# A change to a kernel

A Trainium2 kernel in raw Bass. Each change is traced through the code before it is run; then its result is given, and at the end why.

## The inputs

From the reference program:

~~~python
D_MODEL = 1024
BATCH = 1
SEQ = 128
DEPTH = 2
DEC_BATCH = 1
DEC_SEQ = 256
PAST_LEN = 128
GRID_W = 64
N_MIXERS = 2
N_CONV_LAYERS = (DEPTH + 1) // 2
N_DN_LAYERS = DEPTH // 2
D_FF = 2816
CONV_WIDTH = 31
DN_HEADS = 8
DN_DK = 128
DN_DV = 128
DN_QK = DN_HEADS * DN_DK
DN_VD = DN_HEADS * DN_DV
DN_PROJ = 2 * DN_QK + 2 * DN_VD + 4 * DN_HEADS
DN_SHORT_CONV = 3
DN_CHUNK = 64
N_MOD = 9
DEEPNORM_ALPHA = (2.0 * DEPTH) ** 0.25
DEEPNORM_BETA = (8.0 * DEPTH) ** -0.25
LN_EPS = 1e-5
kernel_name = "hybrid_conv_deltanet_flow_step"
_drawn_inputs = setup_inputs
def setup_inputs(seed: int = 0) -> dict:
    key = jax.random.key(seed)
    ks = jax.random.split(key, 32)
    f32 = jnp.float32
    nrm = lambda i, shape, s: jax.random.normal(ks[i], shape, f32) * s
    d = D_MODEL
    dt = jnp.exp(jax.random.uniform(ks[24], (N_DN_LAYERS, 2, DN_HEADS), f32, np.log(1e-3), np.log(1e-1)))
    return {
        "x_prompt": nrm(0, (BATCH, SEQ, d), 1.0),
        "x_sample": nrm(1, (DEC_BATCH, DEC_SEQ, d), 1.0),
        "state_delta": nrm(2, (DEC_BATCH, N_DN_LAYERS, 2, DN_HEADS, DN_DK, DN_DV), 0.3),
        "c": nrm(3, (DEC_BATCH, d), 1.0),
        "c_ctx": nrm(4, (d,), 1.0),
        "w_mod": nrm(5, (DEPTH, d, N_MOD * d), 0.5 * d ** -0.5),
        "b_mod": nrm(6, (DEPTH, N_MOD * d), 0.02),
        "ln_g": 1.0 + nrm(7, (DEPTH, 3, d), 0.02),
        "ln_b": nrm(8, (DEPTH, 3, d), 0.02),
        "ffn_w_in": nrm(9, (DEPTH, 2, d, 2 * D_FF), d ** -0.5),
        "ffn_w_out": nrm(10, (DEPTH, 2, D_FF, d), DEEPNORM_BETA * D_FF ** -0.5),
        "cv_w1": nrm(11, (N_CONV_LAYERS, d, 2 * d), d ** -0.5),
        "cv_b1": nrm(12, (N_CONV_LAYERS, 2 * d), 0.02),
        "cv_dw": nrm(13, (N_CONV_LAYERS, CONV_WIDTH, d), CONV_WIDTH ** -0.5),
        "cv_dwb": nrm(14, (N_CONV_LAYERS, d), 0.02),
        "cv_ln_g": 1.0 + nrm(15, (N_CONV_LAYERS, d), 0.02),
        "cv_ln_b": nrm(16, (N_CONV_LAYERS, d), 0.02),
        "cv_w2": nrm(17, (N_CONV_LAYERS, d, d), DEEPNORM_BETA * d ** -0.5),
        "cv_b2": nrm(18, (N_CONV_LAYERS, d), 0.02),
        "dn_w_in": nrm(19, (N_DN_LAYERS, d, DN_PROJ), d ** -0.5),
        "dn_conv": nrm(20, (N_DN_LAYERS, DN_SHORT_CONV, 2 * DN_QK + DN_VD), DN_SHORT_CONV ** -0.5),
        "dn_a_log": jnp.log(jax.random.uniform(ks[21], (N_DN_LAYERS, 2, DN_HEADS), f32, 1.0, 16.0)),
        "dn_dt_bias": jnp.log(jnp.expm1(dt)),
        "dn_norm_g": 1.0 + nrm(22, (N_DN_LAYERS, DN_DV), 0.02),
        "dn_w_out": nrm(23, (N_DN_LAYERS, DN_VD, d), DEEPNORM_BETA * DN_VD ** -0.5),
    }
def setup_inputs(seed=0):
    import zlib
    import numpy as np
    out = dict(_drawn_inputs(seed))
    spreads = {}
    factors = {'cv_b1': 8.0,
     'cv_dwb': 8.0,
     'cv_ln_g': 31.196,
     'cv_ln_b': 30.938,
     'cv_b2': 8.0,
     'dn_norm_g': 58.929}
    for name, (base, spread) in spreads.items():
        noise = np.random.default_rng([zlib.crc32(name.encode()), seed]).standard_normal(out[name].shape)
        drawn = base * np.exp(spread * noise) if base else spread * noise
        out[name] = __import__('jax').numpy.asarray(drawn.astype(out[name].dtype))
    for name, factor in factors.items():
        out[name] = (out[name] * factor).astype(out[name].dtype)
    return out
~~~

## The kernel

This version passes the check below. Parts that the changes do not touch are left out, as marked.

~~~python
import numpy as np
import concourse.bass as bass
from concourse import mybir
F32 = mybir.dt.float32
F32R = mybir.dt.float32r
ACT = mybir.ActivationFunctionType
ALU = mybir.AluOpType
ds = bass.ds
P = 128
D = 1024
KC = D // P
DEPTH = 2
DFF = 2816
FC = DFF // P
TP, TS = 128, 256
T = TP + TS
NT = T // P
GW = 64
TAPS = 31
H = 8
ALPHA = (2.0 * DEPTH) ** 0.25
LN_EPS = 1e-5
GROUPS = ((0, 0, TP), (1, TP, T))
RING = 4
DN_BLOCKS = 32
UNITS = (2 * FC + 3 * KC, 2 * KC + KC, 2 * FC + 3 * KC, 2 * FC + 3 * KC, DN_BLOCKS + KC, 2 * FC + 3 * KC)
UNIT0 = tuple(sum(UNITS[:s]) for s in range(6))
FFN_THIRDS = ((0, 8), (8, 15), (15, 22))
COL_BMOD = (0, P)
COL_LNG, COL_LNB = 72, P + 72
COL_DW = 2 * P
# ... lines 32 to 34 left out
MOD_FIRST = 2
MOD_BESIDE_IN = {0: 5, 2: 5}
MOD_BESIDE_OUT = {0: 2, 2: 2, 3: 2}
MOD_COLS = 32
MW = D // 4
def program(nc, x_prompt, x_sample, state_delta, c, c_ctx, w_mod, b_mod, ln_g, ln_b, ffn_w_in, ffn_w_out,
# ... lines 41 to 45 left out
    with ctx:
        def sb(name, shape, dt=F32, where=ctx):
# ... lines 48 to 54 stand in the diff
        h_full = sb("h_full", [P, 4, T])
        w_raw = sb("w_raw", [P, RING, 8, P])
        w_hi = sb("w_hi", [P, RING, 8, P], F32R)
        w_lo = sb("w_lo", [P, RING, 8, P], F32R)
        mod = sb("mod", [P, DEPTH * 72, 2])
        scale1 = sb("scale1", [P, KC, 2])
        h_scale = sb("h_scale", [P, KC, 2])
        h_shift = sb("h_shift", [P, KC, 2])
        gate = sb("gate", [P, KC, 2])
        params = sb("params", [P, 5 * P])
        cond = sb("cond", [P, KC, MOD_COLS])
        ident = sb("ident", [P, P])
# ... lines 67 to 73 stand in the diff
        with ExitStack() as region:
# ... lines 75 to 100 left out
            conv = sb("conv", [P, KC, T], F32, region)
# ... lines 102 to 134 left out
            carrier = sb("carrier", [P, 14], F32, region)
# ... lines 136 to 142 stand in the diff
        inv = h_full[:, 0:2, :].rearrange("p d (t c) -> p d t c", c=P)
        inv_t = h_full[:, 2:4, :].rearrange("p d (t c) -> p d t c", c=P)
        SCAN = ((0, 1, 2), (0, 2, 1))
        LEVELS = 7
        def every_other(ap, n, side):
            if len(ap.shape) == 2:
                return ap.rearrange("p (a s c) -> p a s c", s=2, c=1 << n)[:, :, side]
# ... lines 150 to 155 stand in the diff
            return bank[2 + d] if k != 1 else bank[d]
# ... lines 157 to 160 left out
        table_out = sem("table_out")
# ... lines 162 to 164 left out
        w_lo_ready = sem("w_lo_ready")
        unit_used = sem("unit_used")
        mod_in = [sem(f"mod_in{n}") for n in range(4)]
        mod_used = sem("mod_used")
        mod_copied = sem("mod_copied")
# ... lines 170 to 173 left out
        act_ready = sem("act_ready")
# ... lines 175 to 183 stand in the diff
        sum_v = sem("sum_v")
# ... lines 185 to 187 left out
        normed = sem("normed")
        folded = sem("folded")
        x_ready = sem("x_ready")
        h_ready = sem("h_ready")
        h_hi_ready = sem("h_hi_ready")
        h_lo_ready = sem("h_lo_ready")
# ... lines 194 to 249 left out
        glu_ready = sem("glu_ready")
# ... lines 251 to 256 left out
        conv_mean = sem("conv_mean")
# ... lines 258 to 267 left out
        def norm_of(s):
            return s + (s > 0)
        PE_CHUNK = KC // 2 - 1
# ... lines 271 to 273 left out
        ROW_BESIDE_GLU = 8
# ... lines 275 to 280 stand in the diff
        LAST_UNIT = UNIT0[stages - 1] + UNITS[stages - 1]
        def mod_col(s):
            return 72 * (s // 3) + 24 * (s % 3)
# ... lines 284 to 287 left out
        mod_in_chunk = [MOD_FIRST + sum(MOD_BESIDE_IN.get(k, 0) + MOD_BESIDE_OUT.get(k, 0) for k in range(s)) for s in range(6)]
# ... lines 289 to 401 left out
        def _(pool):
            pool.memset(ident[:, :], 0.0).then_inc(consts, 1)
            pool.wait_ge(consts, 1)
            pool.memset(mean_w[:, :], 1.0 / D).then_inc(consts, 1)
            pool.wait_ge(consts, 2)
            pool.memset(eps[:, :], LN_EPS).then_inc(consts, 1)
            pool.wait_ge(consts, 3)
            pool.memset(table[96:P, 0:2, :], 0.0).then_inc(consts, 1)
# ... lines 410 to 417 stand in the diff
                for o in range(KC):
                    pool.wait_ge(h_hi_ready, KC * k + o + 1)
                    pool.tensor_tensor(h_lo[:, o], h_full[:, o % 4], h_hi[:, o].bitcast(F32), ALU.subtract).then_inc(h_lo_ready, 1)
            def sum_squares(norm):
                for j, (a, b) in enumerate(ADDS):
                    if j < 2:
                        pool.wait_ge(squared, KC * norm + 2 * j + 2)
# ... lines 425 to 430 stand in the diff
                    for tap in range(1, TAPS):
                        n = (TAPS - 1) * o + tap - 1
                        pool.wait_ge(row_tap, n + o + 2)
# ... lines 434 to 440 stand in the diff
            def delta_on_pool():
                done = [0]
                def each(instruction):
                    done[0] += 1
# ... lines 445 to 495 left out
            for s in range(stages):
                if s == 1:
                    pool.wait_ge(mean_ready, s)
                    pool.memset(glu_seq[:, :, :], 0.0).then_inc(pads_ready, 1)
# ... lines 500 to 519 stand in the diff
        def _(act):
            def upper_w(u, slot, lap):
                if not (isinstance(u, int) and u < RING):
                    act.wait_ge(unit_used, u - RING + 1)
                act.wait_ge(w_in[slot], lap * 16)
                act.activation(w_hi[:, slot], w_raw[:, slot], ACT.Copy).then_inc(w_hi_ready, 1)
            def upper_h(k, o):
                act.wait_ge(h_ready, KC * k + o + 1)
                act.activation(h_hi[:, o], h_full[:, o % 4], ACT.Copy).then_inc(h_hi_ready, 1)
            def squares(norm, src):
                for o in range(KC):
                    act.wait_ge(centred, KC * norm + o + 1)
# ... lines 532 to 537 stand in the diff
                        upper_w(u0 + 4 * i + j + RING, j, i + (u0 // RING + 2))
# ... lines 539 to 622 left out
                act.activation(qk_norm[0:H, :], bank[4][0:H, 0:T], ACT.Sqrt, scale=1.0 / P, bias=eps[0:H, :]).then_inc(o_norm_ready, 1)
                for o in range(KC):
                    act.wait_ge(o_gated, H + o + 1)
# ... lines 626 to 633 stand in the diff
            for j in range(2):
                upper_w(j, j, 1)
# ... lines 636 to 639 left out
            for s in range(stages):
                u0 = UNIT0[s]
                if is_ffn[s]:
                    f0 = FC * ffns[s]
                    with act.Fori(0, FC // 2) as i:
                        for q in range(2):
                            act.wait_ge(unit_used, u0 + 4 * i + 2 * q + 2)
                            act.activation(silu_g[:, q], bank[2 + q][:, 0:T], ACT.Silu).then_inc(silu_ready, 1)
                            act.wait_ge(act_ready, f0 + 2 * i + q + 2)
# ... lines 649 to 662 stand in the diff
                        src = glu_row[:, o, :, tap:tap + GW]
                        w = params[:, COL_DW + tap * KC + o:COL_DW + tap * KC + o + 1]
                        if tap == 0:
                            act.wait_ge(glu_ready, o + 2)
# ... lines 667 to 682 left out
                    for tap in range(TAPS):
                        if tap >= 4:
                            act.wait_ge(diag_used, tap - 3)
                        act.activation(diag[:, tap % 4], ident[:, :], ACT.Copy,
                                       scale=params[:, COL_DW + tap * KC + PE_CHUNK:COL_DW + tap * KC + PE_CHUNK + 1]).then_inc(diag_ready, 1)
# ... lines 688 to 690 left out
# ... lines 691 to 697 stand in the diff
                            act.wait_ge(conv_lo, o - 3)
                        act.activation(conv_full[:, o % 4], conv[:, o], ACT.Silu, scale=params[:, COL_CLNG + o:COL_CLNG + o + 1],
                                       bias=params[:, COL_CLNB + o:COL_CLNB + o + 1]).then_inc(conv_act, 1)
                        act.wait_ge(conv_act, o + 1)
                        act.activation(h_hi[:, o], conv_full[:, o % 4], ACT.Copy).then_inc(conv_hi, 1)
                    for o in range(KC):
                        u = u0 + 2 * KC + o
                        act.wait_ge(unit_used, u + 1)
                        if o >= 2:
# ... lines 707 to 724 stand in the diff
                dve.wait_ge(w_hi_ready, u + 1)
                dve.tensor_tensor(w_lo[:, slot], w_raw[:, slot], w_hi[:, slot].bitcast(F32), ALU.subtract).then_inc(w_lo_ready, 1)
# ... lines 727 to 747 left out
            def modulate(k, o, src, scale, shift):
                if KC * k + o >= 4:
                    dve.wait_ge(h_lo_ready, KC * k + o - 3)
                for g, a, b in GROUPS:
# ... lines 752 to 757 stand in the diff
                    dve.tensor_tensor(src[:, o], src[:, o], mean_ps[:, 0:T], ALU.subtract).then_inc(centred, 1)
                for j, (a, b) in enumerate(ADDS):
                    if j < 2:
                        dve.wait_ge(squared, KC * norm + 2 * j + 6)
                    else:
                        dve.wait_ge(sum_v, 3 * norm + 2)
                    dve.tensor_tensor(squares_at[4 + a], squares_at[4 + a], squares_at[4 + b], ALU.add).then_inc(sum_v, 1)
                if meanwhile is not None:
                    meanwhile()
                dve.wait_ge(dev_ready, norm + 1)
                dve.reciprocal(rstd[:, :], rstd[:, :]).then_inc(rstd_ready, 1)
                dve.wait_ge(rstd_ready, norm + 1)
            def conv_on_vector(u0):
# ... lines 771 to 812 left out
                for o in range(KC):
                    glu(o)
                    for j in range(V_BESIDE_GLU):
                        tap_step(*V_TAPS[V_BESIDE_GLU * o + j])
                        if j in (4, 9):
                            u = u0 + 2 * o + (j == 9) + RING
# ... lines 819 to 825 stand in the diff
                with dve.Fori(0, 3 * H // 4) as i:
                    for j in range(4):
                        dve.wait_ge(unit_used, u0 + 4 * i + j + 1)
# ... lines 829 to 968 left out
            for n, started in enumerate((act_ready, r_ready, glu_ready)):
                dve.memset(begun[:, n:n + 1], 0.0).then_inc(started, 1)
            for t in range(5):
                dve.wait_ge(turned, t + 1)
# ... lines 973 to 979 stand in the diff
                copy_mod(g, 0)
                store_mod(g, 0)
# ... lines 982 to 988 stand in the diff
                u0 = UNIT0[s]
                if is_ffn[s]:
                    f0 = FC * ffns[s]
                    def in_pair(pair, beside=None):
                        for q in range(2):
                            if q and beside is not None:
                                copy_mod(mod_in_chunk[s], beside)
                            dve.wait_ge(silu_ready, f0 + 2 * pair + q + 1)
                            dve.tensor_tensor(act_full[:, q], silu_g[:, q], bank[q][:, 0:T], ALU.mult).then_inc(act_ready, 1)
                            dve.wait_ge(act_hi_ready, f0 + 2 * pair + q + 1)
                            dve.tensor_tensor(act_lo[:, ds(2 * pair + q, 1)], act_full[:, ds(q, 1)],
                                              act_hi[:, ds(2 * pair + q, 1)].bitcast(F32), ALU.subtract).then_inc(act_lo_ready, 1)
                            for j in range(2):
                                lower_w(u0 + 4 * pair + 2 * q + j + RING, 2 * q + j)
# ... lines 1003 to 1014 left out
                elif s == 4:
                    delta_on_vector(u0)
                dve.wait_ge(mod_ready, 3 * s + 3)
# ... lines 1018 to 1030 stand in the diff
                        for q in range(12):
                            if q % 3 == 2:
                                add_gated(unit_used, v0 + 12 * i + q + 1, 4 * i + q // 3, bank[(q // 3) % 2])
# ... lines 1034 to 1046 left out
                elif s == 4:
                    for o in range(KC):
                        add_gated(unit_used, u0 + DN_BLOCKS + o + 1, o, bank[2 + o % 2])
# ... lines 1050 to 1072 stand in the diff
                dve.tensor_copy(x_rows[:, t, 512 * half:512 * half + 512], bank[n % 4][:, :]).then_inc(rows_ready, 1)
        @block.tensor
        def _(pe):
# ... lines 1076 to 1079 left out
            def unit(u, slot, ps, hi, lo, chunks, first=True, last=True):
                pe.wait_ge(w_lo_ready, u + 1)
                for n, k in enumerate(chunks):
                    mm = split_product(ps, slot, n, hi[:, k], lo[:, k], first and n == 0, last and n == len(chunks) - 1)
                mm.then_inc(unit_used, 1)
            def units_of_input(u, slots, ready, count):
                pe.wait_ge(w_lo_ready, u + 2)
                for k in range(KC):
                    pe.wait_ge(ready, count + k + 1)
                    for slot, ps in slots:
# ... lines 1090 to 1095 stand in the diff
            def variance(norm):
                for o in range(KC):
                    pe.wait_ge(squared, KC * norm + o + 1)
                    keep_warm(1)
                for j, done in enumerate((sum_g, sum_v)):
                    pe.wait_ge(done, 3 * norm + 3)
                    mm = pe.matmul(var_ps[:, 0:T], mean_w[:, :], squares_at[4 * j], start=(j == 0), stop=(j == 1))
                mm.then_inc(var_added, 1)
                keep_warm(2)
                pe.wait_ge(dev_ready, norm + 1)
                keep_warm(10)
                pe.wait_ge(rstd_ready, norm + 1)
                keep_warm(10)
# ... lines 1109 to 1116 left out
            def turn_mod(g0, i):
                if not (isinstance(i, int) and g0 + i == 0):
                    pe.wait_ge(mod_ready, i + g0)
                pe.wait_ge(mod_copied, i + g0 + 1)
                for e in range(2):
# ... lines 1122 to 1133 stand in the diff
                        pe.wait_ge(v_stored, b - 1)
                    for t in range(NT):
                        mm = pe.transpose(bank[6 + b % 2][:, t * P:(t + 1) * P], v_silu[:, b % 2, t * P:(t + 1) * P], ident[:, :])
                    mm.then_inc(v_turned, 1)
# ... lines 1138 to 1282 left out
                for h in range(H):
                    if h >= 2:
                        pe.wait_ge(o_gated, H + h - 1)
                    pe.matmul(bank[h % 2][:, 0:T], ident[0:H, h:h + 1].to_broadcast([H, P]), qk_norm[0:H, :],
                              start=True, stop=True).then_inc(o_spread, 1)
                units_of_input(u0 + DN_BLOCKS, ((0, bank[2]), (1, bank[3])), o_lo, 0)
# ... lines 1289 to 1294 stand in the diff
                pe.wait_ge(table_in[t], 16 * loads[t])
                if t == 4:
                    pe.wait_ge(table_out, 1)
                pe.transpose(bank[t % 4][:, 0:P], table[:, t, :], ident[:, :]).then_inc(turned, 1)
# ... lines 1299 to 1308 left out
            for g in range(MOD_FIRST):
                for k in range(KC):
                    mod_slice(g, 0, k)
                turn_mod(g, 0)
            for s in range(stages):
# ... lines 1314 to 1347 stand in the diff
                                mod_slice(mod_out_chunk[s], i, k)
# ... lines 1349 to 1362 stand in the diff
                        first, final = tap == 0, tap == TAPS - 1
                        pe.matmul(bank[6][:, 0:TP], diag[:, tap % 4], glu_seq[:, PE_CHUNK, tap:tap + TP], start=first, stop=final)
                        pe.matmul(bank[7][:, 0:TS].rearrange("p (g w) -> p g w", w=GW), diag[:, tap % 4], glu_row[:, PE_CHUNK, :, tap:tap + GW],
                                  start=first, stop=final).then_inc(diag_used, 1)
                    order = [o for o in range(KC - 1) if o != PE_CHUNK] + [PE_CHUNK, KC - 1]
                    for n, o in enumerate(order):
                        if o == PE_CHUNK:
                            pe.wait_ge(tap_p, 2)
                        else:
                            if n == KC - 1:
                                keep_warm(8)
                            pe.wait_ge(tap_v, v_taps_done(o))
                        if o < PE_CHUNK:
# ... lines 1376 to 1382 stand in the diff
                        if o == 0:
# ... lines 1384 to 1403 stand in the diff
        'dn_w_in', 'dn_conv', 'dn_a_log', 'dn_dt_bias', 'dn_norm_g', 'dn_w_out']
# ... lines 1405 to 1419 left out
~~~

## The check

Each version is built for the chip and then run in the instruction-level simulator with its race detector on. The run must end, and the outputs must be finite and agree with the reference within bounds. A version can fail by a data race, a semaphore race, a deadlock, NaN or inf, wrong values, a read of memory that it has not written, or a refusal by the build. The simulator fills memory that was never written with NaN and refuses most reads of bytes that still belong to an earlier tile.

## Change 1, to the kernel above

~~~diff
--- before.py
+++ after.py
@@ -48,7 +48,7 @@
             return where.enter_context(nc.sbuf_tensor(name, shape, dt))
         def sem(name):
             return ctx.enter_context(nc.semaphore(name))
-        x = sb("x", [P, KC, T])
+        z = sb("z", [P, KC, T])
         r = sb("r", [P, KC, T])
         h_hi = sb("h_hi", [P, KC, T], F32R)
         h_lo = sb("h_lo", [P, KC, T], F32R)
@@ -67,7 +67,11 @@
         mean_w = sb("mean_w", [P, P])
         eps = sb("eps", [P, 1])
         begun = sb("begun", [P, 4])
-        r_sum = sb("r_sum", [P, T])
+        rest_sum = sb("rest_sum", [P, T])
+        resid_g = sb("resid_g", [P, DEPTH * 3 * KC])
+        resid_b = sb("resid_b", [P, DEPTH * 3 * KC])
+        tok_mean, tok_mean2, tok_var, tok_dev, tok_rstd, tok_shift = (
+            sb(n, [P, NT]) for n in ("tok_mean", "tok_mean2", "tok_var", "tok_dev", "tok_rstd", "tok_shift"))
         square = sb("square", [P, 4, T])
         k_head = sb("k_head", [P, T])
         rstd = sb("rstd", [P, T])
@@ -136,7 +140,7 @@
         mod_rows = square[:, 0, 0:MW]
         lin = step_p[:, :, :, :].rearrange("p d t c -> p d (t c)")
         v_silu = v_beta[:, :, :, :].rearrange("p d t c -> p d (t c)")
-        z = r
+        half_sum, half_mean = k_head, rstd
         decay = square[:, 0:2, :].rearrange("p d (t c) -> p d t c", c=P)
         q_decay = square[:, 2:4, :]
         q_head = rstd
@@ -150,6 +154,8 @@
             return ap.rearrange("p t (a s c) -> p t a s c", s=2, c=1 << n)[:, :, :, side]
         bank = [ctx.enter_context(nc.psum_tensor(f"bank{n}", [P, 512], F32)) for n in range(8)]
         mean_ps, var_ps = bank[4], bank[5]
+        half_ps, sum_ps, sq_ps = bank[4], bank[5], bank[4]
+        rstd_ps, shift_ps = bank[5], bank[4]
         mod_ps = bank[6][:, 0:MW]
         mod_turned_ps = bank[7][:, 0:2 * P]
         def u_bank(k, d):
@@ -175,9 +181,23 @@
         act_hi_ready = sem("act_hi_ready")
         act_lo_ready = sem("act_lo_ready")
         r_ready = sem("r_ready")
-        r_scaled = sem("r_scaled")
-        r_summed = sem("r_summed")
+        resid_ready = sem("resid_ready")
+        resid_consts = sem("resid_consts")
+        half_summed = sem("half_summed")
+        half_mean_ready = sem("half_mean_ready")
+        half_mean_stored = sem("half_mean_stored")
+        lowered = sem("lowered")
+        shifted = sem("shifted")
+        sq_ready = sem("sq_ready")
+        sq_summed = sem("sq_summed")
+        rest_summed = sem("rest_summed")
         mean_ready = sem("mean_ready")
+        sq_added = sem("sq_added")
+        tok_step = sem("tok_step")
+        tok_dev_ready = sem("tok_dev_ready")
+        rstd_spread = sem("rstd_spread")
+        shift_spread = sem("shift_spread")
+        scaled = sem("scaled")
         centred = sem("centred")
         squared = sem("squared")
         sum_g = sem("sum_g")
@@ -275,6 +295,13 @@
         def v_taps_done(o):
             return (TAPS + 1) * (o + 1 - (o > PE_CHUNK)) + (2 * GR - 1) * max(0, o + 1 - KC // 2)
         squares_at = [square[:, n] for n in range(4)] + [h_full[:, n] for n in range(4)]
+        CENTRED = (4, 0, 1, 5, 2, 3, 6, 7)
+        centred_at = [squares_at[n] for n in (1, 2, 3, 4, 5, 6, 7, 2)]
+        def wait_centred(engine, s, o):
+            if o < 4:
+                engine.wait_ge(shifted, 4 * s + o + 1)
+            else:
+                engine.wait_ge(r_ready, KC * s + o + 2)
         ADDS = ((0, 1), (2, 3), (0, 2))
         DN_CONSTS = 15 + 6 * LEVELS
         GATE_A_BETA = 5
@@ -410,8 +437,6 @@
             pool.wait_ge(consts, 4)
             pool.memset(cond[:, :, :], 0.0).then_inc(consts, 1)
             pool.wait_ge(consts, 5)
-            pool.memset(r_sum[:, :], 0.0).then_inc(r_summed, 1)
-            pool.wait_ge(r_summed, 1)
             pool.affine_select(out=ident[:, :], in_=ident[:, :], compare_op=ALU.not_equal, fill=1.0, base=0,
                                pattern=[[-1, P]], channel_multiplier=1).then_inc(consts, 1)
             def lower_h(k):
@@ -425,6 +450,30 @@
                     else:
                         pool.wait_ge(sum_g, 3 * norm + 2)
                     pool.tensor_tensor(squares_at[a], squares_at[a], squares_at[b], ALU.add).then_inc(sum_g, 1)
+            def residual(k):
+                for o in range(KC):
+                    if k == 0:
+                        pool.wait_ge(h_ready, o + 1)
+                        pool.tensor_scalar(r[:, o], r[:, o], ALPHA, 0.0, ALU.mult, ALU.add).then_inc(resid_ready, 1)
+                    else:
+                        n = (k - 1) * KC + o
+                        pool.tensor_scalar(r[:, o], r[:, o], resid_g[:, n:n + 1], resid_b[:, n:n + 1],
+                                           ALU.mult, ALU.add).then_inc(resid_ready, 1)
+            def sums(s):
+                for o in range(3):
+                    pool.wait_ge(r_ready, KC * s + o + 3)
+                    if o:
+                        pool.wait_ge(half_summed, 3 * s + o)
+                    pool.tensor_tensor(half_sum[:, :], half_sum[:, :] if o else r[:, 0], r[:, o + 1], ALU.add).then_inc(half_summed, 1)
+                for n in range(1, KC - 1):
+                    pool.wait_ge(sq_ready, KC * s + n + 1)
+                    if n > 1:
+                        pool.wait_ge(sq_summed, 6 * s + n - 1)
+                    pool.tensor_tensor(centred_at[0], centred_at[0], centred_at[n], ALU.add).then_inc(sq_summed, 1)
+                    if n == 4:
+                        pool.tensor_tensor(rest_sum[:, :], r[:, 4], r[:, 5], ALU.add).then_inc(rest_summed, 1)
+                pool.wait_ge(rest_summed, 2 * s + 1)
+                pool.tensor_tensor(rest_sum[:, :], rest_sum[:, :], r[:, 6], ALU.add).then_inc(rest_summed, 1)
             def conv_on_pool():
                 for o in range(PE_CHUNK):
                     out = conv[:, o, TP:T].rearrange("p (g w) -> p g w", w=GW)
@@ -434,7 +483,7 @@
                         if n:
                             pool.wait_ge(tap_g, n)
                         pool.tensor_tensor(out, out, row_prod[:, n % 4], ALU.add).then_inc(tap_g, 1)
-                sum_squares(1)
+                sum_squares(0)
                 for o in range(KC):
                     pool.wait_ge(conv_hi, o + 1)
                     pool.tensor_tensor(h_lo[:, o], conv_full[:, o % 4], h_hi[:, o].bitcast(F32), ALU.subtract).then_inc(conv_lo, 1)
@@ -500,20 +549,17 @@
                     pool.wait_ge(pads_ready, 1)
                     pool.memset(glu_row[:, :, :, :], 0.0).then_inc(pads_ready, 1)
                     pool.wait_ge(pads_ready, 2)
-                if s:
-                    pool.wait_ge(mean_ready, s)
-                    pool.memset(r_sum[:, :], 0.0).then_inc(r_summed, 1)
+                if s == 0:
+                    pool.wait_ge(table_out, 2)
+                    pool.tensor_scalar(resid_g[:, :], params[:, COL_LNG:COL_LNG + DEPTH * 3 * KC], ALPHA, 0.0, ALU.mult, ALU.add).then_inc(resid_consts, 1)
+                    pool.tensor_scalar(resid_b[:, :], params[:, COL_LNB:COL_LNB + DEPTH * 3 * KC], ALPHA, 0.0, ALU.mult, ALU.add).then_inc(resid_consts, 1)
+                    pool.wait_ge(resid_consts, 2)
+                residual(s)
                 if s == 4:
                     delta_on_pool()
-                pool.wait_ge(x_ready, KC * (s + 1))
-                pool.tensor_scalar(r[:, :, :], x[:, :, :], ALPHA, 0.0, ALU.mult, ALU.add).then_inc(r_scaled, 1)
                 if s == 1:
                     conv_on_pool()
-                for o in range(KC - 1):
-                    pool.wait_ge(r_ready, KC * s + o + 2)
-                    pool.wait_ge(r_summed, KC * s + o + 1)
-                    pool.tensor_tensor(r_sum[:, :], r_sum[:, :], r[:, o], ALU.add).then_inc(r_summed, 1)
-                sum_squares(norm_of(s))
+                sums(s)
                 if s + 1 < stages:
                     lower_h(s + 1)
         @block.scalar
@@ -532,6 +578,21 @@
                     act.activation(squares_at[o], src[:, o], ACT.Square).then_inc(squared, 1)
                 act.wait_ge(var_added, norm + 1)
                 act.activation(rstd[:, :], var_ps[:, 0:T], ACT.Sqrt, bias=eps[:, :]).then_inc(dev_ready, 1)
+            def centred_squares(s, a, b):
+                for n in range(a, b):
+                    wait_centred(act, s, CENTRED[n])
+                    if n == KC - 1:
+                        act.wait_ge(sq_summed, 6 * s + 1)
+                    act.activation(centred_at[n], r[:, CENTRED[n]], ACT.Square).then_inc(sq_ready, 1)
+            def sqrt_table():
+                act.activation(begun[:, 2:3], eps[:, :], ACT.Sqrt)
+            def modulate(k, o):
+                if o >= 4 or k:
+                    act.wait_ge(h_lo_ready, KC * k + o - 3)
+                act.wait_ge(normed, KC * (k - 1) + o + 1)
+                for g, a, b in GROUPS:
+                    last = act.activation(h_full[:, o % 4, a:b], r[:, o, a:b], ACT.Identity, scale=h_scale[:, o, g:g + 1], bias=h_shift[:, o, g:g + 1])
+                last.then_inc(h_ready, 1)
             def delta_on_scalar(u0):
                 with act.Fori(0, 2 * H // 4) as i:
                     for j in range(4):
@@ -626,8 +687,16 @@
                     act.activation(h_hi[:, o], h_full[:, o % 4], ACT.Copy).then_inc(o_hi, 1)
                 for o in range(KC):
                     u = u0 + DN_BLOCKS + o + RING
+                    if o == KC - 1:
+                        centred_squares(4, 6, 7)
+                        sqrt_table()
+                        centred_squares(4, 7, 8)
                     if u < LAST_UNIT:
                         upper_w(u, o % RING, u // RING + 1)
+                    if o == 5:
+                        centred_squares(4, 0, 3)
+                    if o == 6:
+                        centred_squares(4, 3, 6)
             act.wait_ge(table_out, 5)
             act.activation(cond[:, :, 0], params[:, COL_CCTX:COL_CCTX + KC], ACT.Silu).then_inc(cond_ready, 1)
             act.activation(cond[:, :, 1], params[:, COL_C:COL_C + KC], ACT.Silu).then_inc(cond_ready, 1)
@@ -649,14 +718,15 @@
                             act.activation(act_hi[:, ds(2 * i + q, 1)], act_full[:, ds(q, 1)], ACT.Copy).then_inc(act_hi_ready, 1)
                             for j in range(2):
                                 upper_w(u0 + 4 * i + 2 * q + j + RING, 2 * q + j, i + (u0 // RING + 2))
-                    if s == stages - 1:
-                        for q in range(3 * KC - RING):
+                    for q in range(3 * KC):
+                        if q == 3 * KC - 1:
+                            sqrt_table()
+                            centred_squares(s, 7, 8)
+                        if s < stages - 1 or q < 3 * KC - RING:
                             upper_w(u0 + 2 * FC + q + RING, q % RING, (u0 + 2 * FC + q) // RING + 2)
-                    else:
-                        with act.Fori(0, 2) as i:
-                            for q in range(12):
-                                upper_w(u0 + 2 * FC + 12 * i + q + RING, q % RING,
-                                        i * 3 + ((u0 + 2 * FC + q) // RING + 2))
+                        if q in (15, 18, 21):
+                            n = {15: 0, 18: 3, 21: 6}[q]
+                            centred_squares(s, n, min(n + 3, 7))
                 elif s == 1:
                     def row_product(o, tap):
                         n = (TAPS - 1) * o + tap - 1
@@ -691,7 +761,7 @@
                     for ps, a, b in ((bank[6], 0, TP), (bank[7], TP, T)):
                         act.activation(conv[:, PE_CHUNK, a:b], ps[:, 0:b - a], ACT.Identity,
                                        bias=params[:, COL_DWB + PE_CHUNK:COL_DWB + PE_CHUNK + 1]).then_inc(tap_p, 1)
-                    squares(1, conv)
+                    squares(0, conv)
                     for o in range(KC):
                         act.wait_ge(conv_normed, o + 1)
                         if o >= 4:
@@ -707,18 +777,31 @@
                             act.wait_ge(r_ready, KC * s + o)
                         act.activation(y_biased[:, o % 2], bank[o % 2][:, 0:T], ACT.Identity,
                                        bias=params[:, COL_B2 + o:COL_B2 + o + 1]).then_inc(y_ready, 1)
+                        if o == KC - 1:
+                            centred_squares(s, 6, 7)
+                            sqrt_table()
+                            centred_squares(s, 7, 8)
+                        if o in (5, 6):
+                            centred_squares(s, 3 * o - 15, 3 * o - 12)
                         if u + RING < LAST_UNIT:
                             upper_w(u + RING, o % RING, (u + RING) // RING + 1)
                 elif s == 4:
                     delta_on_scalar(u0)
-                squares(norm_of(s), r)
-                for o in range(KC):
-                    act.wait_ge(normed, KC * s + o + 1)
-                    n = (s // 3 * 3 + s % 3) * KC + o
-                    act.activation(x[:, o], r[:, o], ACT.Identity, scale=params[:, COL_LNG + n:COL_LNG + n + 1],
-                                   bias=params[:, COL_LNB + n:COL_LNB + n + 1]).then_inc(x_ready, 1)
-                    if s + 1 < stages:
+                act.wait_ge(tok_step, 5 * s + 3)
+                act.activation(tok_dev[:, :], tok_var[:, :], ACT.Sqrt, bias=eps[:, :]).then_inc(tok_dev_ready, 1)
+                if s + 1 < stages:
+                    act.wait_ge(folded, 3 * s + 3)
+                    modulate(s + 1, 0)
+                    for o in range(KC):
+                        if o + 1 < KC:
+                            modulate(s + 1, o + 1)
                         upper_h(s + 1, o)
+                else:
+                    for o in range(KC):
+                        act.wait_ge(normed, KC * s + o + 1)
+                        n = s * KC + o
+                        act.activation(r[:, o], r[:, o], ACT.Identity, scale=params[:, COL_LNG + n:COL_LNG + n + 1],
+                                       bias=params[:, COL_LNB + n:COL_LNB + n + 1]).then_inc(x_ready, 1)
         @block.vector
         def _(dve):
             def lower_w(u, slot):
@@ -752,6 +835,51 @@
                     last = dve.tensor_scalar(h_full[:, o % 4, a:b], src[:, o, a:b], scale[:, o, g:g + 1],
                                              shift[:, o, g:g + 1], ALU.mult, ALU.add)
                 last.then_inc(h_ready, 1)
+            def take_half_mean(s):
+                dve.wait_ge(half_mean_ready, s + 1)
+                dve.tensor_scalar(half_mean[:, :], half_ps[:, 0:T], 2.0, None, ALU.mult).then_inc(half_mean_stored, 1)
+                dve.wait_ge(half_mean_stored, s + 1)
+            def lower_mean(s, chunks):
+                for o in chunks:
+                    dve.tensor_tensor(r[:, o], r[:, o], half_mean[:, :], ALU.subtract).then_inc(shifted if o < 4 else lowered, 1)
+            def before_gate(s, o):
+                if o == 4:
+                    take_half_mean(s)
+                    lower_mean(s, (4, 5))
+                if o == 6:
+                    lower_mean(s, (6, 7))
+                if o >= 4:
+                    dve.wait_ge(lowered, 4 * s + o - 3)
+            def after_gate(s, o):
+                if o == 4:
+                    lower_mean(s, (0, 1))
+                if o == 5:
+                    lower_mean(s, (2, 3))
+            def token_scales(s):
+                dve.wait_ge(mean_ready, s + 1)
+                dve.tensor_copy(tok_mean[:, :], sum_ps[:, 0:NT]).then_inc(tok_step, 1)
+                dve.wait_ge(tok_step, 5 * s + 1)
+                dve.tensor_tensor(tok_mean2[:, :], tok_mean[:, :], tok_mean[:, :], ALU.mult).then_inc(tok_step, 1)
+                dve.wait_ge(tok_step, 5 * s + 2)
+                dve.wait_ge(sq_added, s + 1)
+                dve.tensor_tensor(tok_var[:, :], sq_ps[:, 0:NT], tok_mean2[:, :], ALU.subtract).then_inc(tok_step, 1)
+                dve.wait_ge(tok_dev_ready, s + 1)
+                dve.reciprocal(tok_rstd[:, :], tok_dev[:, :]).then_inc(tok_step, 1)
+                dve.wait_ge(tok_step, 5 * s + 4)
+                dve.tensor_tensor(tok_shift[:, :], tok_mean[:, :], tok_rstd[:, :], ALU.mult).then_inc(tok_step, 1)
+            def normalise(s, last_unit):
+                def scale(o):
+                    dve.tensor_tensor(r[:, o], r[:, o], rstd_ps[:, 0:T], ALU.mult).then_inc(scaled, 1)
+                dve.wait_ge(rstd_spread, s + 1)
+                scale(0)
+                dve.wait_ge(shift_spread, s + 1)
+                for o in range(KC):
+                    if o + 1 < KC:
+                        scale(o + 1)
+                    dve.wait_ge(scaled, KC * s + o + 1)
+                    dve.tensor_tensor(r[:, o], r[:, o], shift_ps[:, 0:T], ALU.subtract).then_inc(normed, 1)
+                    if o == 1 and last_unit is not None:
+                        lower_w(last_unit, last_unit % RING)
             def deviation(norm, src, mean_there, count, meanwhile=None):
                 dve.wait_ge(mean_there, count)
                 for o in range(KC):
@@ -819,7 +947,7 @@
                             lower_w(u, u % RING)
                 for o, tap in V_TAPS[V_BESIDE_GLU * KC:]:
                     tap_step(o, tap)
-                deviation(1, conv, conv_mean, 1)
+                deviation(0, conv, conv_mean, 1)
                 for o in range(KC):
                     dve.tensor_tensor(conv[:, o], conv[:, o], rstd[:, :], ALU.mult).then_inc(conv_normed, 1)
             def delta_on_vector(u0):
@@ -973,7 +1101,7 @@
                 dve.tensor_copy(params[:, t * P:(t + 1) * P], bank[t % 4][:, 0:P]).then_inc(table_out, 1)
             for o in range(KC):
                 dve.wait_ge(turned, 5 + o + 1)
-                dve.tensor_copy(x[:, o], bank[o % 2][:, 0:T]).then_inc(x_ready, 1)
+                dve.tensor_copy(r[:, o], bank[o % 2][:, 0:T]).then_inc(x_ready, 1)
             for j in range(2):
                 lower_w(j, j)
             for g in range(MOD_FIRST):
@@ -982,7 +1110,7 @@
             scale_of(0)
             dve.wait_ge(small, 1)
             for o in range(KC):
-                modulate(0, o, x, scale1, mod[:, mod_col(0):mod_col(0) + KC])
+                modulate(0, o, r, scale1, mod[:, mod_col(0):mod_col(0) + KC])
             for j in range(2, RING):
                 lower_w(j, j)
             for s in range(stages):
@@ -1018,13 +1146,15 @@
                 dve.tensor_scalar(gate[:, :, :], mod[:, mod_col(s) + 2 * KC:mod_col(s) + 3 * KC, :],
                                   0.5 if is_ffn[s] else 1.0, None, ALU.mult).then_inc(small, 1)
                 dve.wait_ge(small, 2 * s + 2)
-                dve.wait_ge(r_scaled, s + 1)
+                dve.wait_ge(resid_ready, KC * (s + 1))
                 def add_gated(done, count, o, ps):
+                    before_gate(s, o)
                     dve.wait_ge(done, count)
                     for g, a, b in GROUPS:
                         last = dve.scalar_tensor_tensor(r[:, ds(o, 1), a:b], ps[:, a:b].unsqueeze(1), gate[:, ds(o, 1), g:g + 1],
                                                         r[:, ds(o, 1), a:b], ALU.mult, ALU.add)
                     last.then_inc(r_ready, 1)
+                    after_gate(s, o)
                 if is_ffn[s]:
                     v0 = u0 + 2 * FC
                     def out_body(i, units):
@@ -1050,23 +1180,10 @@
                         if o < KC - 1 and u0 + DN_BLOCKS + o + RING < LAST_UNIT:
                             lower_w(u0 + DN_BLOCKS + o + RING, o % RING)
                 more = s + 1 < stages
-                def meanwhile():
+                if more:
                     fold(s)
-                    lower_w(u0 + UNITS[s] - 1 + RING, (u0 + UNITS[s] - 1) % RING)
-                deviation(norm_of(s), r, mean_ready, s + 1, meanwhile if more else None)
-                if more:
-                    dve.wait_ge(folded, 3 * s + 3)
-                def normalise(o):
-                    dve.tensor_tensor(r[:, o], r[:, o], rstd[:, :], ALU.mult).then_inc(normed, 1)
-                normalise(0)
-                for o in range(KC):
-                    if 0 < o < KC - 1:
-                        normalise(o + 1)
-                    if more:
-                        dve.wait_ge(normed, KC * s + o + 1)
-                        modulate(s + 1, o, r, h_scale, h_shift)
-                    if o == 0:
-                        normalise(1)
+                token_scales(s)
+                normalise(s, u0 + UNITS[s] - 1 + RING if more else None)
             for n in range(2 * NT):
                 half, t = n // NT, n % NT
                 dve.wait_ge(turned, 5 + KC + n + 1)
@@ -1090,6 +1207,50 @@
                         mm = split_product(ps[:, 0:T], slot, k, h_hi[:, k], h_lo[:, k], k == 0, k == KC - 1)
                         if k == KC - 1:
                             mm.then_inc(unit_used, 1)
+            def first_units(u, banks, k0):
+                pe.wait_ge(w_lo_ready, u + 2)
+                for step in range(KC + 2):
+                    for first, k in ((0, step), (2, step - 2)):
+                        if not 0 <= k < KC:
+                            continue
+                        if first == 2 and k == 0:
+                            pe.wait_ge(w_lo_ready, u + 4)
+                        if first == 0:
+                            pe.wait_ge(h_hi_ready, k0 + k + 1)
+                        for slot in (first, first + 1):
+                            pe.matmul(banks[slot][:, 0:T], w_hi[:, slot, k], h_hi[:, k], start=(k == 0), stop=False)
+                        for slot in (first, first + 1):
+                            pe.matmul(banks[slot][:, 0:T], w_lo[:, slot, k], h_hi[:, k], start=False, stop=False)
+                        if first == 0:
+                            pe.wait_ge(h_lo_ready, k0 + k + 1)
+                        for slot in (first, first + 1):
+                            mm = pe.matmul(banks[slot][:, 0:T], w_hi[:, slot, k], h_lo[:, k], start=False, stop=(k == KC - 1))
+                            if k == KC - 1:
+                                mm.then_inc(unit_used, 1)
+            def half_mean_of(s):
+                pe.wait_ge(half_summed, 3 * s + 3)
+                pe.matmul(half_ps[:, 0:T], mean_w[:, :], half_sum[:, :], start=True, stop=True).then_inc(half_mean_ready, 1)
+            def token_sums(ps, src, first, last):
+                for t in range(NT):
+                    mm = pe.matmul(ps[:, t:t + 1], src[:, t * P:(t + 1) * P], mean_w[:, 0:1], start=(first and t == 0), stop=last,
+                                   skip_group_check=True)
+                return mm
+            def moments(s):
+                pe.wait_ge(rest_summed, 2 * s + 2)
+                token_sums(sum_ps, rest_sum, True, False)
+                pe.wait_ge(sq_summed, 6 * s + 6)
+                token_sums(sq_ps, centred_at[0], True, False)
+                pe.wait_ge(r_ready, KC * (s + 1) + 1)
+                token_sums(sum_ps, r[:, KC - 1], False, True).then_inc(mean_ready, 1)
+                pe.wait_ge(sq_ready, KC * (s + 1))
+                token_sums(sq_ps, centred_at[KC - 1], False, True).then_inc(sq_added, 1)
+                keep_warm(2)
+                for ps, src, step, done in ((rstd_ps, tok_rstd, 4, rstd_spread), (shift_ps, tok_shift, 5, shift_spread)):
+                    pe.wait_ge(tok_step, 5 * s + step)
+                    for t in range(NT):
+                        mm = pe.matmul(ps[:, t * P:(t + 1) * P], src[:, t:t + 1].to_broadcast([P, P]), ident[:, :], start=True, stop=True)
+                    mm.then_inc(done, 1)
+                keep_warm(6)
             def keep_warm(n):
                 for _ in range(n):
                     pe.matmul(bank[7][:, 0:P], mean_w[:, :], ident[:, :], start=True, stop=True)
@@ -1122,12 +1283,10 @@
                     mm = pe.transpose(mod_turned_ps[:, e * P:(e + 1) * P], mod_rows[:, e * P:(e + 1) * P], ident[:, :])
                 mm.then_inc(mod_turned, 1)
             def delta_on_tensor(u0):
-                with pe.Fori(0, 2 * H // 4) as i:
+                first_units(u0, bank[0:4], KC * 4)
+                with pe.Fori(1, 2 * H // 4) as i:
                     for j in range(4):
-                        if j == 0:
-                            units_of_input(u0 + 4 * i, ((0, bank[0]), (1, bank[1])), h_lo_ready, KC * 4)
-                        elif j >= 2:
-                            unit(u0 + 4 * i + j, j, bank[j][:, 0:T], h_hi, h_lo, range(KC))
+                        unit(u0 + 4 * i + j, j, bank[j][:, 0:T], h_hi, h_lo, range(KC))
                 def turn_v(b):
                     pe.wait_ge(silu_done, 2 * H + b + 1)
                     if b >= 2:
@@ -1289,6 +1448,8 @@
                 for o in range(2, KC):
                     pe.wait_ge(r_ready, KC * 4 + o)
                     unit(u0 + DN_BLOCKS + o, o % RING, bank[2 + o % 2][:, 0:T], h_hi, h_lo, range(KC))
+                    if o == 4:
+                        half_mean_of(4)
             pe.wait_ge(consts, 6)
             loads = (2, 2, 1, 2, 7)
             for t in range(5):
@@ -1314,34 +1475,42 @@
                 u0 = UNIT0[s]
                 if is_ffn[s]:
                     f0 = FC * ffns[s]
-                    def in_pair(pair, eighth=0, beside=None):
+                    def in_pair(pair, eighth=0, beside=None, first=False):
+                        if first:
+                            first_units(u0, (bank[0], bank[2], bank[1], bank[3]), KC * s)
                         for q in range(2):
                             for j, ps in ((2 * q, bank[q]), (2 * q + 1, bank[2 + q])):
-                                if j == 0:
-                                    units_of_input(u0 + 4 * pair, ((0, bank[0]), (1, bank[2])), h_lo_ready, KC * s)
-                                elif j >= 2:
+                                if not first:
+                                    if j % 2 == 0:
+                                        pe.wait_ge(act_ready, f0 + 2 * pair + q)
                                     unit(u0 + 4 * pair + j, j, ps[:, 0:T], h_hi, h_lo, range(KC))
                                 if beside is not None:
                                     for k in in_slices(eighth + j):
                                         mod_slice(mod_in_chunk[s], beside, k)
-                            pe.wait_ge(act_ready, f0 + 2 * pair + q + 1)
                     if s in MOD_BESIDE_IN:
-                        with pe.Fori(0, MOD_BESIDE_IN[s]) as i:
+                        in_pair(0, 0, 0, first=True)
+                        in_pair(1, 4, 0)
+                        turn_mod(mod_in_chunk[s], 0)
+                        with pe.Fori(1, MOD_BESIDE_IN[s]) as i:
                             in_pair(2 * i, 0, i)
                             in_pair(2 * i + 1, 4, i)
                             turn_mod(mod_in_chunk[s], i)
                         for pair in range(2 * MOD_BESIDE_IN[s], FC // 2):
                             in_pair(pair)
                     else:
-                        with pe.Fori(0, FC // 2) as i:
+                        in_pair(0, first=True)
+                        with pe.Fori(1, FC // 2) as i:
                             in_pair(i)
+                    pe.wait_ge(act_ready, f0 + FC)
                     v0 = u0 + 2 * FC
-                    with pe.Fori(0, 2) as i:
+                    for i in range(2):
                         for q in range(12):
                             a, b = FFN_THIRDS[q % 3]
                             pe.wait_ge(act_lo_ready, f0 + b)
                             unit(v0 + 12 * i + q, q % RING, bank[(q // 3) % 2][:, 0:T], act_hi, act_lo, range(a, b),
                                  first=(a == 0), last=(b == FC))
+                            if i and q == 2:
+                                half_mean_of(s)
                             if q % 3 == 2:
                                 pe.wait_ge(r_ready, KC * s + 4 * i + q // 3 + 1)
                             for k in out_slices(s, q):
@@ -1349,14 +1518,13 @@
                             if s in MOD_BESIDE_OUT and q == KC + 1:
                                 turn_mod(mod_out_chunk[s], i)
                 elif s == 1:
-                    with pe.Fori(0, KC // 2) as i:
+                    first_units(u0, (bank[0], bank[2], bank[1], bank[3]), KC * s)
+                    with pe.Fori(1, KC // 2) as i:
                         for q in range(2):
                             for j, ps in ((2 * q, bank[q]), (2 * q + 1, bank[2 + q])):
-                                if j == 0:
-                                    units_of_input(u0 + 4 * i, ((0, bank[0]), (1, bank[2])), h_lo_ready, KC * s)
-                                elif j >= 2:
-                                    unit(u0 + 4 * i + j, j, ps[:, 0:T], h_hi, h_lo, range(KC))
-                            pe.wait_ge(glu_ready, 2 * i + q + 1)
+                                if j % 2 == 0:
+                                    pe.wait_ge(glu_ready, 2 * i + q)
+                                unit(u0 + 4 * i + j, j, ps[:, 0:T], h_hi, h_lo, range(KC))
                     pe.wait_ge(glu_ready, KC + 1)
                     for tap in range(TAPS):
                         pe.wait_ge(diag_ready, tap + 1)
@@ -1376,7 +1544,7 @@
                             pe.wait_ge(tap_g, (TAPS - 1) * (o + 1))
                         mm = pe.matmul(mean_ps[:, 0:T], mean_w[:, :], conv[:, o], start=(n == 0), stop=(n == KC - 1))
                     mm.then_inc(conv_mean, 1)
-                    variance(1)
+                    variance(0)
                     for o in range(KC):
                         if o >= 2:
                             pe.wait_ge(y_ready, o - 1)
@@ -1384,20 +1552,18 @@
                             units_of_input(u0 + 2 * KC, ((0, bank[0]), (1, bank[1])), conv_lo, 0)
                         elif o >= 2:
                             unit(u0 + 2 * KC + o, o % RING, bank[o % 2][:, 0:T], h_hi, h_lo, range(KC))
+                        if o == 4:
+                            half_mean_of(s)
                 elif s == 4:
                     delta_on_tensor(u0)
-                pe.wait_ge(r_summed, KC * (s + 1))
-                pe.matmul(mean_ps[:, 0:T], mean_w[:, :], r_sum[:, :], start=True, stop=False)
-                pe.wait_ge(r_ready, KC * (s + 1) + 1)
-                pe.matmul(mean_ps[:, 0:T], mean_w[:, :], r[:, KC - 1], start=False, stop=True).then_inc(mean_ready, 1)
-                variance(norm_of(s))
+                moments(s)
             for n in range(2 * NT):
                 half, t = n // NT, n % NT
-                pe.wait_ge(x_ready, KC * stages + 4 * half + 4)
+                pe.wait_ge(x_ready, KC + 4 * half + 4)
                 if n >= 4:
                     pe.wait_ge(rows_ready, n - 3)
                 for o in range(4):
-                    mm = pe.transpose(bank[n % 4][:, o * P:(o + 1) * P], x[:, 4 * half + o, t * P:(t + 1) * P], ident[:, :])
+                    mm = pe.transpose(bank[n % 4][:, o * P:(o + 1) * P], r[:, 4 * half + o, t * P:(t + 1) * P], ident[:, :])
                 mm.then_inc(turned, 1)
 _INS = ['x_prompt', 'x_sample', 'state_delta', 'c', 'c_ctx', 'w_mod', 'b_mod', 'ln_g', 'ln_b', 'ffn_w_in', 'ffn_w_out',
         'cv_w1', 'cv_b1', 'cv_dw', 'cv_dwb', 'cv_ln_g', 'cv_ln_b', 'cv_w2', 'cv_b2',
~~~

### Trace

1. The hunks, in diff order.
 - Buffers: `x` becomes `z` (same size) and the alias `z = r` goes. `r_sum` becomes `rest_sum`. `resid_g/b` [P,48] and six `tok_*` [P,3] are added, 456 bytes per partition. `half_sum, half_mean = k_head, rstd`.
 - PSUM: `half_ps`, `sq_ps` and `shift_ps` are bank 4; `sum_ps` and `rstd_ps` are bank 5.
 - Semaphores: `r_scaled` and `r_summed` go; about sixteen new ones arrive.
 - Tables: `CENTRED`, `centred_at` (square 1,2,3, h_full 0..3, square 2 again), `wait_centred`.
 - Pool: `residual`, `sums`; the conv norm index drops from 1 to 0.
 - ACT: `centred_squares`, `sqrt_table`, `modulate`; the FFN out loop is unrolled.
 - DVE: half-mean lowering around the gates, `token_scales`, `normalise`.
 - PE: `first_units`, `half_mean_of`, `moments`; Fori loops start at 1; bank waits move to before the units.

2. The algebra. `half_sum` is r0+..+r3; the matmul by 1/1024 and the factor 2.0 give the mean of 512 features. It is taken off all eight chunks, so chunks 0..3 sum to zero and `rest_sum` plus r[7] gives the whole mean. The variance is the mean square minus `tok_mean2`. `r` then holds the unscaled norm; `resid_g/b` are ALPHA times columns 72..119 and 200..247, and stage k uses (k-1)*8+o. The old index `s//3*3+s%3` equals s. Values agree.

3. Does `residual(k)` overwrite r before `modulate` reads it? For k=0 it waits `h_ready >= o+1`. For k>0 no wait is printed inside, but the same queue has just run `lower_h(k)`, which waits `h_hi_ready` up to 8k+8; each of those follows `h_ready`, hence the read of r. DVE's gates wait `resid_ready >= 8(s+1)`.

4. Gates, stage s, with `r_ready` starting at 1. Pool's first half add waits 8s+3 (gates 0,1), its third 8s+5 (gate 3). PE then increments `half_mean_ready`. DVE at o=4 waits it, writes `half_mean`, waits `half_mean_stored`, lowers 4 and 5, and waits `lowered >= 4s+1` before its own gate. At o=7 the wait is 4s+4. Lowering r0..r3 needs their gate writes landed; the half-mean chain through Pool supplies this. The Trainium skill warns that DVE's DRAIN does not make a same-engine read-after-write safe, so these waits matter, and they are there.

5. Squares. The order is 4,0,1,5,2,3,6,7. For chunk 4 the wait is 8s+6, gate 4's value. Square 7 reuses square[2] after `sq_summed >= 6s+1`, the add that read it. Pool's adds n=1..6 give six increments, each waiting the previous. At n=4, `sq_ready >= 8s+5` covers chunks 4,0,1,5,2, so r4 and r5 are final; r6 is covered by n=6. `mod_rows` is square[0], which `centred_at` avoids.

6. Can ACT's inserted squares block? In an FFN, after q=15 it needs gate 4 (unit 14) and DVE's `after_gate(4)`; DVE's lowers up to there need uppers already issued. After q=18 gate 5 is at unit 17, after q=21 gate 6 at unit 20, and before upper 23 gate 7 needs unit 23, whose weights were lowered at q=19. PE issues the half mean after unit 14, when Pool needs only gate 3. Stage 1: the square groups at o=5,6,7 each follow y_ready for the gate they need. Stage 4 puts the upper before the squares at o=5,6; at o=7 the chain needs only upper 6. No cycle.

7. Do DVE's `o == 4` tests see integers? `out_body(i, units)` has its calls in left-out lines. The old code lowers the last unit separately, in `meanwhile`, so the two trips cannot be equal and a `units` argument suits static calls. The printed lines raise no contradiction.

8. Moments. `token_sums` sets start only at t=0: the Trainium skill says `first_mm` clears the bits of the whole bank over the written quadrants, so columns 1 and 2 overwrite and the second call accumulates. The two open groups lie in banks 5 and 4, so neither clears the other. `rstd_ps` replaces `sum_ps` after tok_step 5s+4, past the copy at 5s+1; `shift_ps` replaces `sq_ps` after 5s+5, past the subtract at 5s+3. Each spread writes 384 columns of 512. `half_ps` is read before any lowered square exists, so before `sq_ps`.

9. `normalise`: scaled counts 8s+o+1 guard each subtract. Earlier readers of r (ACT squares, Pool sums, PE) all precede `rstd_spread`. ACT waits `folded >= 3s+3` and `normed >= 8s+o+1`. With h_full ring 4, `modulate(4)` waits `h_lo_ready >= 8k+1`, and upper_h(0) was issued earlier on ACT, so it advances. Writing h_full after the squares there is ordered through `sq_summed 6s+6`.

10. `first_units`: at step 2 slots 2,3 wait `w_lo_ready u+4`; the fourth lower is in `normalise` at o=1, needing an upper issued before `tok_dev`. Slots 0,1 increment at step 7 and slots 2,3 at step 9, in unit order. Bank lists (0,2,1,3) match `bank[q]`, `bank[2+q]`; delta uses 0..3.

11. Moved bank waits. FFN pair p,q waits `act_ready >= f0+2p+q`, which is product 2(p-1)+q plus the initial 1. After the pairs, f0+22 frees bank 0; bank 1, at q=3, follows `act_lo_ready >= f0+22`. Conv waits `glu_ready >= 2i+q`, the same form. Delta's Fori(1,4) relies on `w_lo_ready u+1`, which DVE posts for that slot after the earlier unit; the body in between is left out, and the passing units 2 and 3 used the same link.

12. Remaining aliases. k_head and rstd serve delta before its out projection; half sums come after its first gates. The conv's use of rstd ends at `conv_normed`, ahead of gate 4. `sqrt_table` writes begun[:,2:3] after many waits on DVE, past the memset. `keep_warm` writes bank 7 once gate 7's square is ready; the DVE read of the last turned mod slice stands in a left-out line and its place cannot be settled. Pool's memset of glu_seq still waits `mean_ready`, which follows gate 7.

13. Forecast: every printed chain closes. The riskiest new access is Pool's unguarded in-place `residual(k)`, closed by the `h_hi_ready` waits in `lower_h`. The left-out DVE out body and the bank 7 read remain as residual risk; a pass is expected.

Verdict before the run: it passes the check (chance of passing: 77 in 100).

### Result

The version passed the check. It also gave the right result on a Trainium2 chip.

## Why change 1 passed

A near version failed with a data race:

~~~text
RaceCondition: Single-core race (core 0)
WRITE(square) without proper synchronization with prior op WRITE(square) which is Pool instruction #38, but this WRITE is only synchronized with Pool instructions through #32.
Prior Instruction I-1542 :  PL TensorTensor wait:S[sq_summed]>=4 out=[dt.float32@square_set:[[1536, 128], [1, 384]]] in=[dt.float32@square_set:[[1536, 128], [1, 384]], dt.float32@h_full_set+384:[[1536, 128], [1, 384]]] op=AluOpType.add  update:S[sq_summed]++1
Current Instruction I-4392 : DVE TensorCopy wait:S[mod_used]>=72 out=[dt.float32@square_set:[[1536, 128], [1, 256]]] in=[dt.float32@bank6_set:[[512, 128], [1, 256]]]  update:S[mod_copied]++1
~~~

From that version to this one:

~~~diff
--- before.py
+++ after.py
@@ -297,4 +297,5 @@
         squares_at = [square[:, n] for n in range(4)] + [h_full[:, n] for n in range(4)]
         CENTRED = (4, 0, 1, 5, 2, 3, 6, 7)
+        centred_at = [squares_at[n] for n in (1, 2, 3, 4, 5, 6, 7, 2)]
         def wait_centred(engine, s, o):
             if o < 4:
@@ -469,5 +470,5 @@
                     if n > 1:
                         pool.wait_ge(sq_summed, 6 * s + n - 1)
-                    pool.tensor_tensor(squares_at[0], squares_at[0], squares_at[n], ALU.add).then_inc(sq_summed, 1)
+                    pool.tensor_tensor(centred_at[0], centred_at[0], centred_at[n], ALU.add).then_inc(sq_summed, 1)
                     if n == 4:
                         pool.tensor_tensor(rest_sum[:, :], r[:, 4], r[:, 5], ALU.add).then_inc(rest_summed, 1)
@@ -581,5 +582,7 @@
                 for n in range(a, b):
                     wait_centred(act, s, CENTRED[n])
-                    act.activation(squares_at[n], r[:, CENTRED[n]], ACT.Square).then_inc(sq_ready, 1)
+                    if n == KC - 1:
+                        act.wait_ge(sq_summed, 6 * s + 1)
+                    act.activation(centred_at[n], r[:, CENTRED[n]], ACT.Square).then_inc(sq_ready, 1)
             def sqrt_table():
                 act.activation(begun[:, 2:3], eps[:, :], ACT.Sqrt)
@@ -1237,9 +1240,9 @@
                 token_sums(sum_ps, rest_sum, True, False)
                 pe.wait_ge(sq_summed, 6 * s + 6)
-                token_sums(sq_ps, squares_at[0], True, False)
+                token_sums(sq_ps, centred_at[0], True, False)
                 pe.wait_ge(r_ready, KC * (s + 1) + 1)
                 token_sums(sum_ps, r[:, KC - 1], False, True).then_inc(mean_ready, 1)
                 pe.wait_ge(sq_ready, KC * (s + 1))
-                token_sums(sq_ps, squares_at[KC - 1], False, True).then_inc(sq_added, 1)
+                token_sums(sq_ps, centred_at[KC - 1], False, True).then_inc(sq_added, 1)
                 keep_warm(2)
                 for ps, src, step, done in ((rstd_ps, tok_rstd, 4, rstd_spread), (shift_ps, tok_shift, 5, shift_spread)):
~~~

The risky place is scratch reuse. `mod_rows = square[:, 0, 0:MW]` is where DVE puts modulation chunks, and the FFN stages in `MOD_BESIDE_OUT` still make chunks while their out units run. The change moves the squares into that same phase: ACT's `centred_squares` now starts at q=15.

The near version accumulated into `squares_at[0]`, which is `square[:, 0]`. Its message names Pool I-1542, waiting `sq_summed` >= 4 and adding at the accumulator, and DVE I-4392, a copy of 256 columns from bank6 to the start of `square`. The wait value and the operand h_full+384 fit the n=5 add of stage 0. DVE was synchronized with Pool only through #32, while the write is #38.

The line that prevents this is `centred_at = [squares_at[n] for n in (1, 2, 3, 4, 5, 6, 7, 2)]`: index 0 is absent, so the accumulator is `square[:, 1]`. Seven buffers for eight squares means `square[:, 2]` is used twice. `act.wait_ge(sq_summed, 6 * s + 1)` holds the last square until Pool's n=1 add has read the first. PE reads both ends through `centred_at`.

The rule, that two writes to the same bytes need an ordering, comes from the message. In the FFN stages the kernel before the change squared only after `centred`, behind the gates.

The trace in hindsight. Step 5 decided it: "`mod_rows` is square[0], which `centred_at` avoids", with the second use of square[2] closed by `sq_summed >= 6s+1`. It did not follow the modulation copy's timing, which the near run shows to be the danger. Step 13 ranked `residual(k)` as riskiest; the near run points to the scratch instead. Step 7 rested on the left-out calls of DVE's `out_body`, step 12 left the bank 7 read open on left-out lines, and step 11 leaned on the left-out delta body. The pass settles these for the simulator; the chip run gave the right result but does not show the absence of every race.

To carry over. When a change moves scratch writes earlier, into a phase where other work is still running, check every alias of that scratch (here `mod_rows` on `square[:, 0]`), and when a buffer is then used twice, find the wait that follows its last reader.
